# A change to a kernel

A Trainium2 kernel in Tile for eight cores. Each change is traced through the code before it is run; then its result is given, and at the end why.

## The inputs

From the reference program:

~~~python
D_MODEL = 1024
BATCH = 1
SEQ = 128
DEPTH = 1
DEC_BATCH = 1
DEC_SEQ = 1024
PAST_LEN = 128
GRID_W = 64
N_FOURIER_GROUPS = 4
FOURIER_GROUP = D_MODEL // 8
D_FOURIER = N_FOURIER_GROUPS * FOURIER_GROUP
N_HEADS = 8
QK_NOPE = D_MODEL // 16
QK_ROPE = D_MODEL // 32
V_DIM = D_MODEL // 16
Q_RANK = D_MODEL // 4
KV_RANK = D_MODEL // 8
D_ATTN = N_HEADS * V_DIM
ROPE_THETA = 10000.0
EPS = 1e-6
Q_BLOCK = 128
SPLITS = (D_FOURIER, D_FOURIER, Q_RANK, KV_RANK, QK_ROPE, D_ATTN, D_MODEL, D_MODEL)
D_IN = 2 * D_FOURIER + Q_RANK + KV_RANK + QK_ROPE + D_ATTN + 2 * D_MODEL
kernel_name = 'fnet_mla_gated_hybrid_dit_step'
_drawn_inputs = setup_float32
def setup_float32(seed: int = 0) -> dict:
    key = jax.random.key(0)
    ks = jax.random.split(key, 20)
    f32 = jnp.float32
    def nrm(k, shape, scale=1.0):
        return jax.random.normal(k, shape, dtype=f32) * scale
    return {
        'x_prompt': nrm(ks[0], (BATCH, SEQ, D_MODEL)),
        'x_sample': nrm(ks[1], (DEC_BATCH, DEC_SEQ, D_MODEL)),
        'cache_ckv': nrm(ks[2], (DEC_BATCH, DEPTH, PAST_LEN, KV_RANK)),
        'cache_krope': nrm(ks[3], (DEC_BATCH, DEPTH, PAST_LEN, QK_ROPE)),
        'c': nrm(ks[4], (DEC_BATCH, D_MODEL)),
        'c_ctx': nrm(ks[5], (D_MODEL,)),
        'w_ada': nrm(ks[6], (DEPTH, D_MODEL, 3 * D_MODEL), 0.5 * D_MODEL ** -0.5),
        'b_ada': nrm(ks[7], (DEPTH, 3 * D_MODEL), 0.02),
        'w_in': nrm(ks[8], (DEPTH, D_MODEL, D_IN), D_MODEL ** -0.5),
        'q_norm_g': 1.0 + nrm(ks[9], (DEPTH, Q_RANK), 0.02),
        'w_uq': nrm(ks[10], (DEPTH, Q_RANK, N_HEADS * (QK_NOPE + QK_ROPE)), Q_RANK ** -0.5),
        'kv_norm_g': 1.0 + nrm(ks[11], (DEPTH, KV_RANK), 0.02),
        'w_ukv': nrm(ks[12], (DEPTH, KV_RANK, N_HEADS * (QK_NOPE + V_DIM)), KV_RANK ** -0.5),
        'w_f_out': nrm(ks[13], (DEPTH, D_FOURIER, D_MODEL), D_FOURIER ** -0.5),
        'w_a_out': nrm(ks[14], (DEPTH, D_ATTN, D_MODEL), D_ATTN ** -0.5),
        'w_out': nrm(ks[15], (DEPTH, D_MODEL, D_MODEL), D_MODEL ** -0.5),
        'final_norm_g': 1.0 + nrm(ks[16], (D_MODEL,), 0.02),
    }
def setup_float32(seed=0):
    import zlib
    import numpy as np
    out = dict(_drawn_inputs(seed))
    spreads = {}
    factors = {'cache_ckv': 8.0,
     'cache_krope': 8.0,
     'q_norm_g': 8.0,
     'w_uq': 3.951,
     'final_norm_g': 2.857}
    for name, (base, spread) in spreads.items():
        noise = np.random.default_rng([zlib.crc32(name.encode()), seed]).standard_normal(out[name].shape)
        drawn = base * np.exp(spread * noise) if base else spread * noise
        out[name] = __import__('jax').numpy.asarray(drawn.astype(out[name].dtype))
    for name, factor in factors.items():
        out[name] = (out[name] * factor).astype(out[name].dtype)
    return out
def setup_inputs():
    return {k: jnp.asarray(v).astype(jnp.bfloat16) for k, v in setup_float32(0).items()}
~~~

## The kernel

This version passes the check below.

~~~python
import numpy as np
import concourse.bass as bass
import concourse.tile as tile
from concourse import mybir
from concourse.libnrt import PhysicalAddress
from concourse.kernels.custom_comms.operand import get_peer_info
ALLC = ("core_a", "core_b", "hbm")
G = [list(range(8))]
F32 = mybir.dt.float32
F16 = mybir.dt.float16
BF = mybir.dt.bfloat16
AF = mybir.ActivationFunctionType
ALU = mybir.AluOpType
EPS = 1e-6
QSCALE = 96.0 ** -0.5
def input_shard_spec():
    return {
        "x_prompt": (None, ALLC, None),
        "x_sample": (None, ALLC, None),
        "w_ada": (None, None, ALLC),
        "b_ada": (None, ALLC),
        "w_ukv": (None, None, ("core_a", "core_b")),
    }
def _tables():
    f16 = np.float16
    ident = np.eye(128)
    a = np.arange(128)
    ang = 2 * np.pi * np.outer(a, a) / 128
    til = np.zeros((128, 128))
    for (d, c0, g) in ((0, 8, -1.0), (8, 0, 1.0), (16, 24, -1.0), (24, 16, 1.0)):
        for i in range(8):
            til[96 + c0 + i, d + i] = g
    cst = np.concatenate([ident, til, np.cos(ang), np.sin(ang)], 1).astype(f16)
    n = np.arange(1024)
    row, col = n // 64, n % 64
    inv = 10000.0 ** (-np.arange(0, 16, 2) / 16)
    ar, ac = row[:, None] * inv, col[:, None] * inv
    an = np.concatenate([ar, ar, ac, ac], -1)
    cos, sin = np.cos(an).T, np.sin(an).T
    rope = np.zeros((8, 128, 144), np.float32)
    for r in range(8):
        for p in range(2):
            t = 128 * r + 2 * np.arange(64) + p
            c0 = p * 64
            rope[r, 0:32, c0:c0 + 64] = cos[:, t]
            rope[r, 32:64, c0:c0 + 64] = sin[:, t]
        rope[r, 0:32, 128:144] = 1.0
        rope[r, 64:128] = rope[r, 0:64] * QSCALE
    loc = np.concatenate([2 * np.arange(64), 2 * np.arange(64) + 1])
    seq = np.zeros((2, 128, 2, 4, 512), f16)
    pr = np.zeros((2, 128, 2, 64), f16)
    tp = np.arange(128)
    for p in range(2):
        k = 2 * np.arange(512) + p
        for r in range(4):
            th = 2 * np.pi * ((np.outer(128 * r + loc, k)) % 1024) / 1024
            seq[p, :, 0, r] = np.cos(th)
            seq[p, :, 1, r] = -np.sin(th)
        kp = 2 * np.arange(64) + p
        th = 2 * np.pi * (np.outer(tp, kp) % 128) / 128
        pr[p, :, 0] = np.cos(th)
        pr[p, :, 1] = -np.sin(th)
    sg = np.ones((8, 128, 1), np.float32)
    sg[1::2] = -1.0
    sel = np.zeros((8, 128, 8), np.float32)
    for r in range(8):
        sel[r, :, r] = 1.0
    rs = np.concatenate([rope, sg, sel], 2)
    tab = np.concatenate([pr.reshape(2, 128, 128), seq.reshape(2, 128, 4096)], 2)
    return cst, rs, tab
def _chip(arm):
    base = arm.logical - arm.logical % 8
    cores = [PhysicalAddress(arm.pa.node_id, arm.pa.rid, pnc) for pnc in range(8)]
    return arm.logical % 8, {q.to_logical() - base: q for q in cores}
def kernel(tc, ins, outs):
    nc = tc.nc
    cst_n, rs_n, tab_n = _tables()
    cst_d = nc.inline_tensor(cst_n, name="cst_tab")
    rs_d = nc.inline_tensor(rs_n, name="rope_tab")
    tab_d = nc.inline_tensor(tab_n, name="seq_tab")
    V, A, P, T = nc.vector, nc.scalar, nc.gpsimd, nc.tensor
    from contextlib import ExitStack
    with ExitStack() as st:
        sb = st.enter_context(tc.sbuf_pool(name="sb", bufs=1))
        wk = st.enter_context(tc.sbuf_pool(name="wk", bufs=2))
        pmm = st.enter_context(tc.psum_pool(name="pmm", bufs=2))
        psm = st.enter_context(tc.psum_pool(name="psm", bufs=3))
        pst = st.enter_context(tc.psum_pool(name="pst", bufs=2))
        po = st.enter_context(tc.psum_pool(name="po", bufs=1))
        st.enter_context(tc.manual_schedule())
        def mm(dt=F32, n=512):
            return pmm.tile([128, n], dt, name="mm", tag="mm")
        def m2(dt=F32, n=512):
            return psm.tile([128, n], dt, name="m2", tag="ps")
        def pi(ap):
            return ap.rearrange("q (p i) -> q p i", p=2)
        def ip(ap):
            return ap.rearrange("q (i p) -> q p i", p=2)
        modA = sb.tile([128, 8, 6], F32, name="modA")
        ckvA = sb.tile([128, 8, 144], F16, name="ckvA")
        K = [sb.tile([128, 8, 144], F16, name=f"K{a}") for a in range(2)]
        Kc = [sb.tile([128, 128], F16, name=f"Kc{a}") for a in range(2)]
        Qs = sb.tile([128, 2, 8, 64], F16, name="Qs")
        Qp = sb.tile([128, 2, 8, 8], F16, name="Qp")
        uR = sb.tile([128, 8, 144], BF, name="uR")
        XR = sb.tile([128, 8, 144], BF, name="XR")
        H = sb.tile([128, 2, 8, 160], F16, name="H")
        Mr = sb.tile([128, 8, 144], BF, name="Mr")
        yA = [sb.tile([128, 8, 256], BF, name=f"yA{h}") for h in range(4)]
        yP = sb.tile([128, 8, 129], F32, name="yP")
        xpA = sb.tile([16, 8, 128], BF, name="xpA")
        mgpA = sb.tile([128, 8, 8, 16], BF, name="mgpA")
        hT = H[:, 0]
        cc = st.enter_context(tc.collective(replica_groups=G, shared_outs=[xpA[:], modA[:], ckvA[:], K[0][0:96], K[1][0:96], Qs[0:96], Qp[0:96], uR[:], XR[:], H[:, 1], Mr[:], mgpA[:], *[t[:] for t in yA], yP[:]], sems=18))
        S = list(cc.sems)
        def gather(out, in_, pat, a2a=False):
            s = S.pop(0)
            inc = cc.remote_dma_broadcast_einops(out, in_, remote_sem=s, **({"rearrange": pat} if a2a else {"repeat": pat}))
            cc.wait_inc(s, inc, acquire=[out])
        def to_peer(out, in_):
            s = S.pop(0)
            for arm in tc.SwitchCoreId([mybir.EngineType.Pool], n=128):
                r, chip = _chip(arm)
                i = get_peer_info(arm.pa, chip[r ^ 1])
                cc.remote_dma(out, in_, remote_sem=s, pid=i.peer_pid, routing_id=i.peer_routing_id, dma_engine_mask=i.peer_dma_mask)
                cc.wait_inc(s, bin(i.peer_dma_mask).count("1"), acquire=[out])
        def to_root(first, pairs):
            ss_ = [S.pop(0) for _ in range(1 + len(pairs))]
            for arm in tc.SwitchCoreId([mybir.EngineType.Pool], n=128):
                r, chip = _chip(arm)
                i = get_peer_info(arm.pa, chip[0])
                mask = {n: bin(get_peer_info(q, chip[0]).peer_dma_mask).count("1") for n, q in chip.items()}
                for k, (s, (out, in_)) in enumerate(zip(ss_, [first] + pairs)):
                    if r or k == 0:
                        cc.remote_dma(out[:, r, :], in_, remote_sem=s, pid=i.peer_pid, routing_id=i.peer_routing_id, dma_engine_mask=i.peer_dma_mask)
                    if r == 0:
                        cc.wait_inc(s, sum(c for n, c in mask.items() if n or k == 0), acquire=[out])
        hist = []
        def sync_dep(a, b):
            tc.add_manual_dep(a.ins, b.ins.name, mybir.DependencyInfo(mybir.DependencyClass.Sync, mybir.DependencyReason.DATA), reason="pace")
        def load(out, in_, lag=2, after=None):
            d = nc.sync.dma_start(out=out, in_=in_)
            if lag and len(hist) >= lag:
                sync_dep(d, hist[-lag])
            if after is not None:
                sync_dep(d, after)
            hist.append(d)
        winv = ins["w_in"][0].rearrange("(k p) n -> p k n", p=128)
        def wtile(name, n, tag=None):
            return sb.tile([128, 8, n], BF, name=name, tag=tag or name)
        xt = sb.tile([128, 1024], BF, name="xt")
        xp = sb.tile([128, 128], BF, name="xp")
        cs = sb.tile([128, 2, 8], BF, name="cs")
        wada = sb.tile([128, 8, 384], BF, name="wada", tag="wada")
        bada = sb.tile([128, 3], BF, name="bada")
        cst = sb.tile([128, 512], F16, name="cst")
        nc.scalar.dma_start(out=cs[:, 0, :], in_=ins["c"][0].rearrange("(p k) -> p k", k=8))
        nc.scalar.dma_start(out=cs[:, 1, :], in_=ins["c_ctx"].rearrange("(p k) -> p k", k=8))
        A.preload_act_table_set("natural_log_exp_and_others")
        wadav = ins["w_ada"][0].rearrange("(p k) n -> p k n", k=8)
        nc.sync.dma_start(out=wada[:, 0:4, :], in_=wadav[:, 0:4, :])
        nc.sync.dma_start(out=xp[:], in_=ins["x_prompt"][0].rearrange("t (k d) -> (t k) d", k=8))
        nc.sync.dma_start(out=xt[:], in_=ins["x_sample"][0])
        nc.sync.dma_start(out=wada[:, 4:8, :], in_=wadav[:, 4:8, :])
        nc.sync.dma_start(out=bada[:], in_=ins["b_ada"][0].rearrange("(i m) -> m i", i=3))
        nc.sync.dma_start(out=cst[:, 0:256], in_=cst_d[:, 0:256])
        ident, dftc = cst[:, 0:128], cst[:, 256:512]
        wlr = wtile("wlr", 416)
        load(wlr[:, 0:4, :], winv[:, 0:4, 1024:1440], 0)
        pid = nc.sync.partition_id()
        par = nc.sync.snap(pid % 2)
        onc = sb.tile([128, 2, 128], BF, name="onc")
        wrm = sb.tile([128, 512], BF, name="wrm")
        epsT = sb.tile([128, 1], F32, name="epsT")
        ss = sb.tile([128, 2], F32, name="ss")
        nm = sb.tile([128, 2, 5], F16, name="nm")
        Vt = sb.tile([128, 10, 2, 65], BF, name="Vt")
        V.memset(wrm[:], 1.0)
        V.memset(epsT[:], EPS)
        blk = sb.tile([128, 128], F32, name="blk")
        P.memset(blk[:], 1.0)
        for base, a, b in ((0, -8, 1), (7, 8, -1)):
            P.affine_select(blk[:].rearrange("p (g i) -> p g i", i=8), blk[:].rearrange("p (g i) -> p g i", i=8), pattern=[[a, 16], [0, 8]], compare_op=ALU.is_ge, fill=0.0, base=base, channel_multiplier=b)
        P.memset(H[:, 0, :, 144:160], 0.0)
        P.memset(yP[:], 0.0)
        def warm(n):
            pw_ = po.tile([128, 512], F32, name="pwarm", tag="pr")
            for _ in range(n):
                T.matmul(pw_[:], wrm[:, 0:128], wrm[:], start=True, stop=True)
        warm(8)
        ex = sb.tile([128, 2, 8], F32, name="ex")
        A.activation(ex[:], cs[:], AF.Exp, scale=-1.0)
        V.tensor_scalar(ex[:], ex[:], 1.0, None, ALU.add)
        V.reciprocal(ex[:], ex[:])
        sc16 = sb.tile([128, 8, 2], F16, name="sc16")
        V.tensor_tensor(sc16[:].rearrange("p k c -> p c k"), ex[:], cs[:], ALU.mult)
        V.memset(onc[:, 0], 1.0 / 128)
        V.memset(onc[:, 1], 1.0 / 256)
        V.memset(nm[:], 0.0)
        P.memset(Vt[:, :, :, 64:65], 1.0)
        one2 = 2.0 ** -7 * (1 + 0x3C00 / 2.0 ** 23)
        def rows(t, v):
            ap = t[96:97] if v else t[96:128]
            if len(ap.shape) > 2:
                ap = ap.rearrange("p r c -> p (r c)") if len(ap.shape) == 3 else ap.rearrange("p a r c -> p (a r c)")
            P.memset(ap.bitcast(F32), one2 if v else 0.0)
        for t in (Qs, Qp, K[0], Kc[0], K[1], Kc[1]):
            rows(t, 0)
        for t in (K[0], Kc[0], K[1], Kc[1]):
            rows(t, 1)
        junk = sb.tile([128, 1024], BF, name="junk")
        rs = sb.tile([128, 2], F32, name="rs")
        A.activation(junk[:, 0:128], xp[:], AF.Square, accum_out=ss[:, 1:2])
        A.activation(junk[:], xt[:], AF.Square, accum_out=ss[:, 0:1])
        rsa = A.activation(rs[:, 0:1], ss[:, 0:1], AF.Ln, scale=1.0 / 1024, bias=epsT[:])
        A.activation(rs[:, 0:1], rs[:, 0:1], AF.Exp, scale=-0.5)
        xhp = sb.tile([128, 128], F16, name="xhp")
        pss = pst.tile([128, 512], F32, name="pss", tag="s2")
        T.matmul(pss[:, 0:1], blk[:], ss[:, 1:2], start=True, stop=True)
        A.activation(rs[:, 1:2], pss[:, 0:1], AF.Ln, scale=1.0 / 1024, bias=epsT[:])
        A.activation(rs[:, 1:2], rs[:, 1:2], AF.Exp, scale=-0.5)
        pa = mm()
        for kh in range(2):
            for i in range(3):
                for k in range(4 * kh, 4 * kh + 4):
                    T.matmul(pa[:, 2 * i:2 * i + 2], wada[:, k, i * 128:(i + 1) * 128], sc16[:, k, :], start=(k == 0 and i == 0), stop=(k == 7), skip_group_check=True)
            if kh == 0:
                warm(1)
        mods = sb.tile([128, 3, 2], F32, name="mods")
        madd = V.tensor_tensor(mods[:], pa[:, 0:6].rearrange("p (i c) -> p i c", c=2), bada[:].unsqueeze(2).broadcast_to([128, 3, 2]), ALU.add)
        gather(modA[:], mods[:].rearrange("p i c -> p (i c)"), "R p f -> S p R f")
        xh = sb.tile([128, 1024], F16, name="xh", tag="xh")
        for h in range(2):
            V.tensor_scalar(xh[:, 512 * h:512 * h + 512], xt[:, 512 * h:512 * h + 512], rs[:, 0:1], None, ALU.mult)
        rs_t = sb.tile([128, 153], F32, name="rs_t")
        load(wlr[:, 4:8, :], winv[:, 4:8, 1024:1440], 0, rsa)
        load(rs_t[:], rs_d[bass.ds(pid, 1)].rearrange("a p c -> (a p) c"), 0)
        rope, sg, sel = rs_t[:, 0:144], rs_t[:, 144:145], rs_t[:, 145:153]
        kg = sb.tile([128, 3], BF, name="kg")
        nc.sync.dma_start(out=kg[:, 0:1], in_=ins["kv_norm_g"][0].rearrange("(k p) -> p k", p=128))
        nc.sync.dma_start(out=kg[:, 1:3], in_=ins["q_norm_g"][0].rearrange("(k p) -> p k", p=128))
        wu = wtile("wu", 512)
        def load_w(t, c0, lag=2, step=None, after=None, hs=(0, 1)):
            for h in hs:
                if step is None:
                    src = winv[:, :, c0 + 256 * h:c0 + 256 * h + 256]
                else:
                    src = winv[:, :, bass.ds(nc.sync.snap(par * step + c0 + 256 * h), 256)]
                load(t[:, :, 256 * h:256 * h + 256], src, lag, after)
        load_w(wu, 0, 0, None, None, (0,))
        wuq = sb.tile([128, 2, 8, 96], BF, name="wuq", tag="wuq")
        load(wuq[:], ins["w_uq"][0].rearrange("(k p) (h e) -> p k h e", p=128, h=8), 0)
        wz = wtile("wz", 512)
        wg = [wtile(f"wg{i}", 512) for i in range(2)]
        load_w(wz, 512, 0, 928, None, (0,))
        cch = sb.tile([128, 160], BF, name="cch")
        nc.sync.dma_start(out=cch[:, 0:128], in_=ins["cache_ckv"][0, 0])
        nc.sync.dma_start(out=cch[:, 128:160], in_=ins["cache_krope"][0, 0])
        wukv = sb.tile([128, 2, 128], BF, name="wukv")
        nc.sync.dma_start(out=wukv[:], in_=ins["w_ukv"][0].rearrange("p (a e) -> p a e", a=2))
        nc.sync.dma_start(out=cst[:, 256:512], in_=cst_d[:, 256:512])
        tab = sb.tile([128, 4224], F16, name="tab")
        tabv = tab_d[bass.ds(par, 1)].rearrange("a p c -> (a p) c")
        prt = tab[:, 0:128].rearrange("p (a b) -> p a b", a=2)
        seq = tab[:, 128:4224].rearrange("p (a b c) -> p a b c", a=2, b=4)
        wfa = sb.tile([128, 4, 1024], BF, name="wfa")
        def load_fa(name):
            nc.sync.dma_start(out=wfa[:], in_=ins[name][0].rearrange("(k p) n -> p k n", p=128))
        gB = sb.tile([128, 1024], BF, name="gB", tag="wada")
        wop = sb.tile([128, 8, 128], BF, name="wop", tag="wlr")
        xps = sb.tile([16, 8, 128], BF, name="xps", tag="wuq")
        xpc = sb.tile([128, 128], BF, name="xpc")
        gPo = sb.tile([128, 128], BF, name="gPo")
        wo = sb.tile([128, 8, 1024], BF, name="wo")
        wov = ins["w_out"][0].rearrange("(k p) n -> p k n", p=128)
        pts = []
        for h in range(2):
            pt = mm(F16, 512)
            pv = pt[:].rearrange("p (k c) -> p k c", k=4)
            pts.append(pv)
            for k in range(4):
                d0 = (2 * k + h) * 128
                T.transpose(pv[:, k, :], xh[:, d0:d0 + 128], ident)
        ptp = pst.tile([128, 1024], F16, name="ptp", tag="s2")
        V.tensor_scalar(xhp[:], xp[:], rs[:, 1:2], None, ALU.mult)
        T.transpose(ptp[:, 0:128], xhp[:], ident)
        warm(4)
        mv = modA[:].rearrange("p r (i c) -> p (r i) c", c=2)
        sc1 = sb.tile([128, 8, 2], F32, name="sc1")
        V.tensor_scalar(sc1[:], mv[:, 8:16, :], 1.0, None, ALU.add)
        tpm = sb.tile([128, 8, 16], F32, name="tpm", tag="tpm")
        V.tensor_tensor(tpm[:], ptp[:, 0:128].rearrange("q (t k) -> q k t", k=8), sc1[:, :, 1:2].broadcast_to([128, 8, 16]), ALU.mult)
        V.tensor_tensor(hT[:, :, 128:144].rearrange("q k (p i) -> q k p i", p=2), tpm[:].rearrange("q k (i p) -> q k p i", p=2),
                        mv[:, 0:8, 1:2].unsqueeze(3).broadcast_to([128, 8, 2, 8]), ALU.add)
        for kk in range(8):
            pv = pts[kk % 2][:, kk // 2]
            if kk % 2 == 0:
                hv = V.tensor_scalar(pi(hT[:, kk, 0:128]), ip(pv), sc1[:, kk, 0:1], mv[:, kk, 0:1], ALU.mult, ALU.add)
            else:
                A.activation(pi(hT[:, kk, 0:128]), ip(pv), AF.Identity, scale=sc1[:, kk, 0:1], bias=mv[:, kk, 0:1])
        gBc = sb.tile([128, 8, 128], F16, name="gBc", tag="gBc")
        gRow = sb.tile([128, 1024], F16, name="gRow", tag="xh")
        def g_bc(h):
            P.tensor_scalar(gBc[:, 4 * h:4 * h + 4], mv[:, 16 + 4 * h:20 + 4 * h, 0:1].broadcast_to([128, 4, 128]), 0.5, None, ALU.mult)
        g_bc(0)
        to_peer(H[:, 1], H[:, 0])
        g_bc(1)
        wr = sb.tile([128, 2, 8, 128], BF, name="wr")
        for (d, s) in ((104, 64), (120, 80)):
            P.tensor_copy(wr[:, :, :, d:d + 8], wuq[:, :, :, s:s + 8])
        kgf = sb.tile([128, 3], F32, name="kgf")
        wkv = sb.tile([128, 2, 2, 64], BF, name="wkv")
        wk_ap = wkv[:, 0].rearrange("c a e -> c (a e)")
        wv_ap = wkv[:, 1].rearrange("c a e -> c (a e)")
        c16 = sb.tile([128, 160], F16, name="c16")
        cT = sb.tile([128, 128], F16, name="cT")
        pl = m2()
        pk = m2()
        KO = (1, 0, 3, 2, 5, 4, 7, 6)
        for k in KO:
            for g, c0 in ((0, 256), (1, 0), (2, 128)):
                T.matmul(pl[:, 144 * g:144 * g + 144], wlr[:, k, c0:c0 + 128], hT[:, k, 0:144], start=(k == 1 and g == 0), stop=(k == 6), skip_group_check=True)
        for k in KO:
            T.matmul(pk[:, 0:144], wlr[:, k, 288:416], hT[:, k, 0:144], start=(k == 1), stop=(k == 6))
        sq = sb.tile([128, 432], BF, name="sq")
        A.activation(sq[:, 144:432], pl[:, 144:432], AF.Square)
        A.activation(sq[:, 0:144], pl[:, 0:144], AF.Square)
        krs = sb.tile([32, 144], F16, name="krs")
        kr0 = sb.tile([128, 144], F16, name="kr0", tag="kr0")
        kt1 = sb.tile([32, 144], F32, name="kt1")
        kt2 = sb.tile([32, 144], F32, name="kt2")
        V.tensor_copy(kr0[96:128], pk[96:128, 0:144])
        V.tensor_copy(kgf[:], kg[:])
        V.tensor_tensor(kt1[:], pk[96:128, 0:144], rope[0:32, :], ALU.mult)
        uS = sb.tile([128, 4, 2, 144], BF, name="uS")
        def u_part(h):
            pu = mm()
            for t in range(2):
                g = 2 * h + t
                for k in range(8):
                    T.matmul(pu[:, t * 144:(t + 1) * 144], wu[:, k, g * 128:(g + 1) * 128], hT[:, k, 0:144], start=(k == 0), stop=(k == 7))
            return pu
        def u_evac(h, pu):
            A.copy(uS[:, 2 * h:2 * h + 2, 0, :], pu[:, 0:288].rearrange("p (a c) -> p a c", a=2))
            P.tensor_copy(uS[:, 2 * h:2 * h + 2, 1, :], uS[:, 2 * h:2 * h + 2, 0, :])
        pn = pst.tile([128, 512], F32, name="pn", tag="s2")
        pn2 = m2()
        pr_ = pst.tile([128, 512], F32, name="pr_", tag="s2")
        T.matmul(pn[:, 144:288], onc[:, 1], sq[:, 144:288], start=True, stop=False)
        T.matmul(pn[:, 144:288], onc[:, 1], sq[:, 288:432], start=False, stop=True)
        T.matmul(pn2[:, 0:144], onc[:, 0], sq[:, 0:144], start=True, stop=True)
        pu0 = u_part(0)
        T.matmul(pr_[0:32, 0:144], cst[96:128, 128:160], kr0[96:128], start=True, stop=True)
        rl = sb.tile([128, 288], F32, name="rl", tag="rl")
        A.activation(rl[:, 144:288], pn[:, 144:288], AF.Ln, bias=epsT[:])
        A.activation(rl[:, 144:288], rl[:, 144:288], AF.Exp, scale=-0.5)
        A.activation(rl[:, 0:144], pn2[:, 0:144], AF.Ln, bias=epsT[:])
        A.activation(rl[:, 0:144], rl[:, 0:144], AF.Exp, scale=-0.5)
        for (d, s) in ((96, 72), (112, 88)):
            A.activation(wr[:, :, :, d:d + 8], wuq[:, :, :, s:s + 8], AF.Copy, scale=-1.0)
        u_evac(0, pu0)
        A.preload_act_table_set("exp_and_others")
        ckvn = sb.tile([128, 144], F16, name="ckvn")
        cqn = sb.tile([128, 2, 144], F16, name="cqn")
        for t in range(2):
            V.scalar_tensor_tensor(cqn[:, t, :], pl[:, 144 * (t + 1):144 * (t + 2)], kgf[:, t + 1:t + 2], rl[:, 144:288], ALU.mult, ALU.mult)
        for h in range(2):
            V.tensor_copy(wr[:, :, 4 * h:4 * h + 4, 0:96], wuq[:, :, 4 * h:4 * h + 4, :])
        kvn = V.scalar_tensor_tensor(ckvn[:], pl[:, 0:144], kgf[:, 0:1], rl[:, 0:144], ALU.mult, ALU.mult)
        V.tensor_tensor(kt2[:], pr_[0:32, 0:144], rope[32:64, :], ALU.mult)
        krl = V.tensor_tensor(krs[:], kt1[:], kt2[:], ALU.add)
        gather(ckvA[:], ckvn[:], "R q c -> S q R c")
        gather(K[0][64:96], krs[:], "R q c -> S q R c")
        gather(K[1][64:96], krs[:], "R q c -> S q R c")
        load_w(wz, 512, 0, 928, krl, (1,))
        qs = sb.tile([96, 8, 2, 64], F16, name="qs")
        qsp = sb.tile([96, 8, 2, 8], F16, name="qsp")
        def sp(ap):
            return ap[:, :, 0:128].rearrange("q a (p i) -> q a p i", p=2)
        def prm(ap):
            return ap[:, :, 128:144].rearrange("q a (p i) -> q a p i", p=2)
        pqs = []
        for j in range(4):
            pq = mm() if j == 0 else (pst.tile([128, 512], F32, name="pq", tag="s2") if j < 3 else m2())
            for a in range(2):
                for k in range(2):
                    T.matmul(pq[:, a * 144:(a + 1) * 144], wr[:, k, 2 * j + a, :], cqn[:, k, :], start=(k == 0), stop=(k == 1))
            pqs.append(pq[:, 0:288].rearrange("p (a c) -> p a c", a=2))
        pgr = []
        for h in range(2):
            pg = m2()
            for k in range(4):
                T.matmul(pg[:, k * 128:(k + 1) * 128], gBc[:, 4 * h + k, :], ident, start=True, stop=True)
            pgr.append(pg)
        qts = [sb.tile([128, 2, 144], F16, name=f"qt{j}") for j in range(4)]
        qt2 = [sb.tile([96, 2, 144], F16, name=f"qu{j}") for j in range(4)]
        def q_mult(j):
            V.tensor_tensor(qts[j][64:128], pqs[j][64:128], rope[64:128, :].unsqueeze(1).broadcast_to([64, 2, 144]), ALU.mult)
        qlast = [None]
        def q_rest(j):
            qo = qs[:, 2 * j:2 * j + 2].rearrange("q p a i -> q a p i")
            qpo = qsp[:, 2 * j:2 * j + 2].rearrange("q p a i -> q a p i")
            (A.copy, P.tensor_copy, A.copy, V.tensor_copy)[j](qt2[j][64:96], qts[j][96:128])
            A.activation(qo[0:64], sp(pqs[j][0:64]), AF.Copy, scale=QSCALE)
            A.activation(qpo[0:64], prm(pqs[j][0:64]), AF.Copy, scale=QSCALE)
            qlast[:] = [V.tensor_tensor(qo[64:96], sp(qts[j][64:96]), sp(qt2[j][64:96]), ALU.add)]
            P.tensor_tensor(qpo[64:96], prm(qts[j][64:96]), prm(qt2[j][64:96]), ALU.add)
        q_mult(0)
        for j in range(4):
            if j < 3:
                q_mult(j + 1)
            q_rest(j)
            if j == 2:
                P.tensor_copy(c16[:], cch[:])
        load_w(wu, 0, 0, None, qlast[0], (1,))
        load_w(wg[0], 1952, 0, 1024, qlast[0], (0,))
        load(xps[:], ins["x_prompt"][0].rearrange("t (s c) -> t s c", s=8), 0)
        load_w(wg[0], 1952, 3, 1024, None, (1,))
        load_w(wg[1], 2464, 2, 1024)
        for (c0, c1) in ((0, 2176), (2176, 4224)):
            load(tab[:, c0:c1], tabv[:, c0:c1])
        with tc.If(par == 0) as cmp:
            load_fa("w_f_out")
        with cmp.Else():
            load_fa("w_a_out")
        for h in range(4):
            load(wo[:, 2 * h:2 * h + 2, :], wov[:, 2 * h:2 * h + 2, :])
        load(wop[:], ins["w_out"][0].rearrange("(k p) (r n) -> r p k n", p=128, r=8)[bass.ds(pid, 1)].rearrange("a p k n -> (a p) k n"))
        load(gPo[:], ins["final_norm_g"].rearrange("(r n) -> r n", r=8)[bass.ds(pid, 1)].broadcast_to([128, 128]))
        load(gB[:], ins["final_norm_g"][:].unsqueeze(0).broadcast_to([128, 1024]))
        gather(Qs[0:96], qs[:], "R q S a i -> S q a R i", a2a=True)
        gather(Qp[0:96], qsp[:], "R q S a i -> S q a R i", a2a=True)
        gPc = sb.tile([128, 8], F32, name="gPc")
        gps = sb.tile([128, 1], F32, name="gps")
        sz = sb.tile([128, 4, 2, 144], BF, name="sz")
        tg = sb.tile([128, 8, 2, 144], F16, name="tg")
        hx = [H[:, :, k, 0:144] for k in range(8)]
        def fillers():
            for g in range(4):
                pz = mm()
                for k in range(8):
                    T.matmul(pz[:, 0:288], wz[:, k, g * 128:(g + 1) * 128], hx[k], start=(k == 0), stop=(k == 7))
                tz = wk.tile([128, 288], F32, name="tz")
                A.activation(tz[:], pz[:, 0:288], AF.Tanh, scale=0.5)
                zc = wk.tile([128, 288], BF, name="zc")
                A.copy(zc[:], pz[:, 0:288])
                P.tensor_scalar(tz[:], tz[:], 1.0, None, ALU.add)
                P.tensor_tensor(sz[:, g].rearrange("p o c -> p (o c)"), tz[:], zc[:], ALU.mult)
                yield
            for g in range(8):
                pg = mm()
                for k in range(8):
                    T.matmul(pg[:, 0:288], wg[g // 4][:, k, (g % 4) * 128:(g % 4 + 1) * 128], hx[k], start=(k == 0), stop=(k == 7))
                A.activation(tg[:, g].rearrange("p o c -> p (o c)"), pg[:, 0:288], AF.Tanh, scale=0.5)
                yield
        fl = fillers()
        def fill(n=1):
            for _ in range(n):
                next(fl, None)
        V.tensor_copy(wkv[:].rearrange("c t a e -> c a t e"), wukv[:].rearrange("c a (t e) -> c a t e", t=2))
        cp = sb.tile([128, 8, 8, 2], F16, name="cp")
        V.tensor_copy(cp[:], ckvA[:, :, 128:144].rearrange("c r (p i) -> c r i p", p=2))
        V.tensor_copy(gRow[:, 512:1024], pgr[1][:])
        ckf = ckvA[:].rearrange("c r i -> c (r i)")
        def k_mm(n):
            pkk = m2() if n else pst.tile([128, 512], F32, name="pkk", tag="s2")
            T.matmul(pkk[:, 0:384], wk_ap, ckf[:, n * 384:(n + 1) * 384], start=True, stop=True)
            return pkk
        def k_ev(n, pkk):
            for a in range(2):
                dst, src = K[a][0:64].rearrange("c r i -> c (r i)")[:, n * 384:(n + 1) * 384], pkk[64 * a:64 * a + 64, 0:384]
                (A.copy if n == 1 else V.tensor_copy)(dst, src)
        fill(1)
        A.copy(gRow[:, 0:512], pgr[0][:])
        fill(1)
        kb0 = k_mm(0)
        pc = po.tile([128, 256], F16, name="pc", tag="pr")
        T.transpose(pc[:, 0:128], c16[:, 0:128], ident)
        T.transpose(pc[0:32, 128:256], c16[:, 128:160], ident)
        V.tensor_copy(cT[:], pc[:, 0:128])
        for a in range(2):
            A.copy(Kc[a][64:96, :], pc[0:32, 128:256])
        k_ev(0, kb0)
        k_ev(1, k_mm(1))
        pkc = m2()
        T.matmul(pkc[:, 0:128], wk_ap, cT[:], start=True, stop=True)
        V.tensor_copy(Kc[0][0:64, :], pkc[0:64, 0:128])
        V.tensor_copy(Kc[1][0:64, :], pkc[64:128, 0:128])
        fill(1)
        k_ev(2, k_mm(2))
        kp = [sb.tile([128, 8, 8, 2], F16, name=f"kp{a}") for a in range(2)]
        for a in range(2):
            V.tensor_copy(kp[a][:], K[a][:, :, 128:144].rearrange("c r (p i) -> c r i p", p=2))
        vs = [ckvA[:, r, 0:128] for r in range(8)] + [cT[:], cp[:].rearrange("c r i p -> c (r i p)")]
        for n in range(0, 10, 4):
            pvv = pst.tile([128, 512], F32, name="pvv", tag="s2") if n < 8 else po.tile([128, 512], F32, name="pvv", tag="pr")
            m = min(4, 10 - n)
            for t in range(m):
                T.matmul(pvv[:, t * 128:(t + 1) * 128], vs[n + t], wv_ap, start=True, stop=True)
            (V.tensor_copy if n == 4 else A.copy)(Vt[:, n:n + m, :, 0:64], pvv[:, 0:m * 128].rearrange("p (t a e) -> p t a e", t=m, a=2))
        fill(1)
        Xs = sb.tile([128, 8, 144], BF, name="Xs")
        Xv = Xs[:].rearrange("c (i b) (o t) -> c i b o t", b=2, o=2)
        on = sb.tile([128, 4, 2, 64], F16, name="on")
        onp = sb.tile([64, 2, 64], F16, name="onp")
        QA = [Qs[:, a].rearrange("q r i -> q (r i)") for a in range(2)]
        QP = [Qp[:, a].rearrange("q r i -> q (r i)") for a in range(2)]
        mxs = sb.tile([128, 2, 4, 3], F32, name="mxs")
        KP = [kp[a][:].rearrange("c r i p -> c (r i p)") for a in range(2)]
        UN = [(a, f) for a in range(2) for f in range(2)]
        AX = mybir.AxisListType.X
        def max_step(u, s):
            a, f = UN[u]
            ps = m2()
            if s == 0:
                for t in range(2):
                    q0 = (2 * f + t) * 128
                    T.matmul(ps[:, t * 128:(t + 1) * 128], QA[a][:, q0:q0 + 128], Kc[a][:], start=True, stop=True)
                if f == 0:
                    T.matmul(ps[0:64, 256:384], QP[a][:], KP[a], start=True, stop=True)
                V.tensor_reduce(mxs[:, a, 2 * f:2 * f + 2, 2:3], ps[:, 0:256].rearrange("p (t k) -> p t k", t=2), AX, ALU.max)
                if f == 0:
                    V.tensor_reduce(nm[0:64, a, 4:5], ps[0:64, 256:384], AX, ALU.max, negate=True)
            else:
                t, n = 2 * f + (s - 1) // 2, (s - 1) % 2
                T.matmul(ps[:], QA[a][:, t * 128:(t + 1) * 128], K[a][:, 4 * n:4 * n + 4, 0:128], start=True, stop=True)
                V.tensor_reduce(mxs[:, a, t, n:n + 1], ps[:], AX, ALU.max)
                if s == 4:
                    V.tensor_reduce(nm[:, a, 2 * f:2 * f + 2], mxs[:, a, 2 * f:2 * f + 2, :], AX, ALU.max, negate=True)
        def row(u):
            a, f = UN[u]
            prow = m2(F16, 384)
            for t in range(2):
                T.transpose(prow[0:1, t * 128:(t + 1) * 128], nm[:, a, 2 * f + t:2 * f + t + 1], ident)
            if f == 0:
                T.transpose(prow[0:1, 256:384], nm[:, a, 4:5], ident)
            A.copy(QA[a][96:97, 256 * f:256 * f + 256], prow[0:1, 0:256])
            if f == 0:
                A.copy(QP[a][96:97], prow[0:1, 256:320])
        pov = [None, None]
        pes = {}
        def s_step(u, s):
            a, f = UN[u]
            if f == 0 and s == 0:
                pov[a] = po.tile([128, 5, 65], F32, name="pov", tag="pr")
            pe = wk.tile([128, 512], BF, name="pe", bufs=4)
            s2 = pst.tile([128, 512], F32, name="s2", tag="s2")
            q = QA[a][:, 256 * f:256 * f + 256]
            if s < 4:
                n = 512
                for j in range(2):
                    T.matmul(s2[:, 256 * j:256 * j + 256], K[a][:, 2 * s + j, 0:128], q, start=True, stop=True)
            else:
                n = 256 if f else 320
                T.matmul(s2[:, 0:256], Kc[a][:], q, start=True, stop=True)
                if f == 0:
                    T.matmul(s2[:, 256:320], KP[a], QP[a], start=True, stop=True)
            A.activation(pe[:, 0:n], s2[:, 0:n], AF.Exp)
            pes[u, s] = pe
        def p_v(u, s):
            a, f = UN[u]
            pe = pes.pop((u, s))
            for j in range(2 if s < 4 else 1):
                kt = 2 * s + j
                for t in range(2):
                    T.matmul(pov[a][:, 2 * f + t, :], pe[:, 256 * j + t * 128:256 * j + (t + 1) * 128], Vt[:, kt, a, :], start=(u % 2 == 0 and kt == 0 and t == 0), stop=(kt == 8), skip_group_check=True)
            if s == 4 and f == 0:
                T.matmul(pov[a][0:64, 4, :], pe[:, 256:320], Vt[:, 9, a, :], start=False, stop=True, skip_group_check=True)
        def norm_o(a):
            rc = wk.tile([128, 5], F32, name="rc")
            p_ = pov[a]
            V.reciprocal(rc[:, 0:4].unsqueeze(2), p_[:, 0:4, 64:65])
            V.reciprocal(rc[0:64, 4:5], p_[0:64, 4, 64:65])
            V.scalar_tensor_tensor(on[:, :, a, :], p_[:, 0:4, 0:64], 0.5, rc[:, 0:4].unsqueeze(2).broadcast_to([128, 4, 64]), ALU.mult, ALU.mult)
            V.tensor_scalar(onp[:, a, :], p_[0:64, 4, 0:64], rc[0:64, 4:5], 0.5, ALU.mult, ALU.mult)
        uc = sb.tile([128, 4, 128], F16, name="uc", tag="rl")
        up = sb.tile([128, 8, 8, 2], F16, name="up")
        ud = sb.tile([128, 5, 256], F16, name="ud")
        def dft_c(n, m):
            pd = mm()
            for t in range(m):
                l = uc[:, n + t] if n + t < 4 else up[:].rearrange("c r i p -> c (r i p)")
                T.matmul(pd[:, t * 256:(t + 1) * 256], l, dftc, start=True, stop=True)
            V.tensor_copy(ud[:, n:n + m, :], pd[:, 0:m * 256].rearrange("p (t f) -> p t f", t=m))
        wog = sb.tile([128, 8, 1024], BF, name="wog")
        def w_gate(k):
            V.tensor_tensor(wog[:, k, :], wo[:, k, :], gRow[:], ALU.mult)
        scl = 0.5 / float(np.sqrt(1024 * 128.0))
        pfs = []
        def pf_part(cs2):
            if cs2 == 0:
                pfs.append(m2())
            for r in range(4):
                T.matmul(pfs[0][:], ud[:, r, cs2 * 128:(cs2 + 1) * 128], seq[:, cs2, r, :], start=(cs2 == 0 and r == 0), stop=(cs2 == 1 and r == 3))
        def pf_out():
            A.activation(Xv[:, :, 0, :, 0:64], pfs[0][:].rearrange("c (i o t) -> c i o t", i=4, o=2), AF.Copy, scale=scl)
            pfp = m2()
            for cs2 in range(2):
                T.matmul(pfp[:, 0:64], ud[:, 4, cs2 * 128:(cs2 + 1) * 128], prt[:, cs2, :], start=(cs2 == 0), stop=(cs2 == 1))
            A.activation(Xv[:, :, 0, :, 64:72], pfp[:, 0:64].rearrange("c (i o t) -> c i o t", i=4, o=2), AF.Copy, scale=0.5 / 128.0)
        steps = [(u, s) for u in range(4) for s in range(5)]
        EX, LAG, PV = {}, 7, 2
        for i in range(21 + LAG + PV):
            if i in (6, 21):
                row((i - 6) // 5)
            if i < 20:
                max_step(*steps[i])
            elif i < 23:
                dft_c(*((0, 2), (2, 2), (4, 1))[i - 20])
            elif i == 27:
                fill()
            elif i in (24, 25):
                pf_part(i - 24)
            elif i == 26:
                pf_out()
            if i == 1:
                u_evac(1, u_part(1))
            if i == 1:
                gather(uR[:], uS[:].rearrange("c g p i -> c (g p) i"), "R c S i -> S c R i", a2a=True)
                gather(xpA[:], xps[:], "R t S c -> S t R c", a2a=True)
                for r in range(8):
                    load(xpc[16 * r:16 * r + 16, :], xpA[:, r, :], 0)
            if i == 4:
                P.tensor_tensor(gPc[:], mv[:, 16:24, 1], sel, ALU.mult)
                P.tensor_scalar(gPc[:], gPc[:], 0.5, None, ALU.mult)
            if i in (3, 5, 20):
                fill()
            if i == 8:
                P.tensor_scalar(uc[:], uR[:, 4:8, 0:128], sg[:, 0:1], None, ALU.mult)
                P.tensor_tensor(uc[:], uc[:], uR[:, 0:4, 0:128], ALU.add)
                P.tensor_copy(up[:], uR[:, :, 128:144].rearrange("c r (p i) -> c r i p", p=2))
            if i == 22:
                V.tensor_reduce(gps[:], gPc[:], AX, ALU.add)
            if 20 < i < 29:
                w_gate(i - 21)
            if i in (11, 16):
                row((i - 6) // 5)
            if 0 <= i - LAG < 20:
                s_step(*steps[i - LAG])
            j = i - LAG - PV - (i > 18)
            if i != 19 and 0 <= j < 20:
                p_v(*steps[j])
                if j == 9:
                    norm_o(0)
        norm_o(1)
        fill(1)
        pA = m2(F16, 576)
        for t in range(4):
            T.transpose(pA[:, t * 128:(t + 1) * 128], on[:, t].rearrange("q a e -> q (a e)"), ident)
        T.transpose(pA[:, 512:576], onp[:].rearrange("q a e -> q (a e)"), ident[0:64, 0:64])
        pAs = pA[:, 0:512].rearrange("c (i o t) -> c i o t", i=4, o=2)
        pAp = pA[:, 512:576].rearrange("c (i o t) -> c i o t", i=4, o=2)
        for o in range(2):
            V.tensor_copy(Xv[:, :, 1, o, 0:64], pAs[:, :, 1 - o, :])
            V.tensor_copy(Xv[:, :, 1, o, 64:72], pAp[:, :, 1 - o, :])
        gather(XR[:], Xs[:], "R c S i -> S c R i", a2a=True)
        fill(100)
        A.preload_act_table_set("natural_log_exp_and_others")
        Xm = sb.tile([128, 4, 2, 144], BF, name="Xm")
        M = sb.tile([128, 2, 8, 144], BF, name="M")
        mg = sb.tile([128, 8, 128], BF, name="mg")
        mgp = sb.tile([128, 8, 16], BF, name="mgp")
        def mg_add(k):
            V.tensor_tensor(mg[:, k:k + 2].rearrange("c k (i p) -> c k p i", p=2), M[:, 0, k:k + 2, 0:128].rearrange("c k (p i) -> c k p i", p=2),
                            Mr[:, k:k + 2, 0:128].rearrange("c k (p i) -> c k p i", p=2), ALU.add)
        def mgp_add(k):
            P.tensor_tensor(mgp[:, k:k + 4], M[:, 0, k:k + 4, 128:144], Mr[:, k:k + 4, 128:144], ALU.add)
        for o in range(2):
            for c0, n, t0 in ((0, 64, 0), (128, 8, 64)):
                V.tensor_tensor(Xm[:, :, o, c0:c0 + 2 * n].rearrange("c g (p i) -> c g p i", p=2),
                                XR[:, :, o * 72 + t0:o * 72 + t0 + n].rearrange("c (g p) i -> c g p i", p=2),
                                sz[:, :, o, c0:c0 + 2 * n].rearrange("c g (p i) -> c g p i", p=2), ALU.mult)
        for n in range(8):
            py = mm() if n % 2 else pst.tile([128, 512], F32, name="py", tag="s2")
            for k in range(4):
                T.matmul(py[:, 0:288], wfa[:, k, n * 128:(n + 1) * 128], Xm[:, k].rearrange("c o t -> c (o t)"), start=(k == 0), stop=(k == 3))
            V.scalar_tensor_tensor(M[:, :, n, :], tg[:, n], 1.0, py[:, 0:288].rearrange("p (o c) -> p o c", o=2), ALU.add, ALU.mult)
            if n % 4 == 3:
                to_peer(Mr[:, n - 3:n + 1], M[:, 1, n - 3:n + 1])
            if n == 6:
                mg_add(0)
        pws = [m2(), m2(), m2()]
        PW = [pws[0][:], pws[1][:, 0:256], pws[2][:, 0:256]]
        WC = ((0, 512), (512, 768), (768, 1024))
        for h in range(3):
            T.matmul(PW[h], ident, xt[:, WC[h][0]:WC[h][1]], start=True, stop=False)
        mgp_add(0)
        mg_add(2)
        mgp_add(4)
        mg_add(4)
        mg_add(6)
        gather(mgpA[:].rearrange("q r k t -> q r (k t)"), mgp[:].rearrange("q k t -> q (k t)"), "R q c -> S q R c")
        s3 = sb.tile([128, 4], F32, name="s3")
        r3 = sb.tile([128, 4], F32, name="r3")
        pp = po.tile([128, 8, 16], F32, name="pp", tag="pr")
        def w_main(kh, h, k0=None, k1=None):
            for k in range(4 * kh if k0 is None else k0, 4 * kh + 4 if k1 is None else k1):
                T.matmul(PW[h], mg[:, k, :], wog[:, k, WC[h][0]:WC[h][1]], start=False, stop=(k == 7))
        ppx = pst.tile([128, 512], F32, name="ppx", tag="s2")
        oT = sb.tile([128, 128], F16, name="oT", tag="kr0")
        zp = sb.tile([128, 129], F32, name="zp", tag="tpm")
        yt = sb.tile([128, 1024], BF, name="yt", tag="gBc")
        ys = [yt[:, 256 * h:256 * h + 256] for h in range(4)]
        for h in range(3):
            w_main(0, h)
        T.matmul(ppx[:, 0:128], ident, xpc[:], start=True, stop=False)
        w_main(1, 0)
        for k in range(8):
            T.matmul(pp[:], wop[:, k, :], mgpA[:, :, k, :], start=(k == 0), stop=(k == 7))
        V.tensor_scalar(oT[:].rearrange("q (r i p) -> q r p i", r=8, p=2), pp[:].rearrange("q r (p i) -> q r p i", p=2), gps[:], None, ALU.mult)
        w_main(1, 1)
        T.matmul(ppx[:, 0:128], oT[:], ident, start=False, stop=True)
        w_main(1, 2)
        A.activation(junk[:, 0:512], PW[0], AF.Square, accum_out=s3[:, 0:1])
        A.activation(junk[:, 768:1024], PW[1], AF.Square, accum_out=s3[:, 2:3])
        V.tensor_scalar(r3[:, 0:1], s3[:, 0:1], 1.0 / 1024, EPS, ALU.mult, ALU.add)
        V.tensor_tensor(zp[:, 0:128], ppx[:, 0:128], gPo[:], ALU.mult)
        V.scalar_tensor_tensor(r3[:, 0:1], s3[:, 2:3], 1.0 / 1024, r3[:, 0:1], ALU.mult, ALU.add)
        A.activation(junk[:, 512:640], ppx[:, 0:128], AF.Square, accum_out=zp[:, 128:129])
        A.activation(junk[:, 640:896], PW[2], AF.Square, accum_out=s3[:, 1:2])
        A.activation(r3[:, 1:2], s3[:, 1:2], AF.Ln, scale=1.0 / 1024, bias=r3[:, 0:1])
        A.activation(r3[:, 1:2], r3[:, 1:2], AF.Exp, scale=-0.5)
        pso = mm(F16, 256)
        T.transpose(pso[:, 0:128], cp[:].rearrange("c r i p -> c (r i p)"), ident)
        T.transpose(pso[:, 128:160], kp[0][64:96].rearrange("c r i p -> c (r i p)"), ident[64:96, 64:96])
        sto = sb.tile([128, 160], BF, name="sto")
        V.tensor_copy(sto[:], pso[:, 0:160])
        nc.sync.dma_start(out=outs[2][0, 0], in_=sto[:, 0:128])
        nc.sync.dma_start(out=outs[3][0, 0], in_=sto[:, 128:160])
        for h in range(4):
            src = PW[0][:, 256 * h:256 * h + 256] if h < 2 else PW[h - 1]
            V.scalar_tensor_tensor(ys[h], src, r3[:, 1:2], gB[:, 256 * h:256 * h + 256], ALU.mult, ALU.mult)
        to_root((yP[:], zp[:]), [(yA[h][:], ys[h]) for h in range(4)])
        A.activation(junk[:, 0:8], yP[:, :, 128:129].rearrange("t r o -> t (r o)"), AF.Copy, accum_out=r3[:, 2:3])
        A.activation(r3[:, 3:4], r3[:, 2:3], AF.Ln, scale=1.0 / 1024, bias=epsT[:])
        A.activation(r3[:, 3:4], r3[:, 3:4], AF.Exp, scale=-0.5)
        jv, yv = junk[:].rearrange("t (r d) -> t r d", r=8), yP[:, :, 0:128]
        V.tensor_scalar(jv[:, 4:8], yv[:, 4:8], r3[:, 3:4], None, ALU.mult)
        A.activation(jv[:, 0:4], yv[:, 0:4], AF.Copy, scale=r3[:, 3:4])
        o1 = outs[1][0].rearrange("(r t) d -> t r d", r=8)
        with tc.If(pid == 0):
            for h in range(2):
                nc.sync.dma_start(out=o1[:, 0, 512 * h:512 * h + 512], in_=yt[:, 512 * h:512 * h + 512])
            for h in range(2):
                nc.sync.dma_start(out=outs[0][0][:, 512 * h:512 * h + 512], in_=junk[:, 512 * h:512 * h + 512])
            for h in range(4):
                nc.sync.dma_start(out=o1[:, 1:8, 256 * h:256 * h + 256], in_=yA[h][:, 1:8, :])
~~~

## The check

Each version is built for the chip and then run in the instruction-level simulator with its race detector on. The run must end, and the outputs must be finite and agree with the reference within bounds. A version can fail by a data race, a semaphore race, a deadlock, NaN or inf, wrong values, a read of memory that it has not written, or a refusal by the build. The simulator fills memory that was never written with NaN and refuses most reads of bytes that still belong to an earlier tile. Tile gives a tile its slot at its first write; tiles of one tag take their slots in the order in which the code first writes them, while other ready work may be reordered; a deadlock over slots is found when the kernel is built. The race detector takes semaphore waits and drains, with what follows from them, as order. Queue order serves between TensorE's matmuls and transposes, except in the row-tile case below; on another engine it does not order a compute instruction's write after an earlier compute instruction's read, whatever the distance. It also counts as data races, when nothing orders them, two engines on one PSUM bank and 32-partition quadrant, reads included; two matmuls from different row tiles of one tiling mode into one bank and quadrant; and two Pool instructions in which different Q7 cores both read or both write the same 16 partitions, the cores being counted from each operand's start partition. A wait on an engine's compute instruction covers its earlier compute instructions. Most reads of SBUF or PSUM bytes last written under another tensor's name are refused, padding included.

## Change 1, to the kernel above

~~~diff
--- before.py
+++ after.py
@@ -107,11 +107,11 @@
         H = sb.tile([128, 2, 8, 160], F16, name="H")
         Mr = sb.tile([128, 8, 144], BF, name="Mr")
         yA = [sb.tile([128, 8, 256], BF, name=f"yA{h}") for h in range(4)]
-        yP = sb.tile([128, 8, 129], F32, name="yP")
+        yP = sb.tile([128, 8, 130], BF, name="yP")
         xpA = sb.tile([16, 8, 128], BF, name="xpA")
         mgpA = sb.tile([128, 8, 8, 16], BF, name="mgpA")
         hT = H[:, 0]
-        cc = st.enter_context(tc.collective(replica_groups=G, shared_outs=[xpA[:], modA[:], ckvA[:], K[0][0:96], K[1][0:96], Qs[0:96], Qp[0:96], uR[:], XR[:], H[:, 1], Mr[:], mgpA[:], *[t[:] for t in yA], yP[:]], sems=18))
+        cc = st.enter_context(tc.collective(replica_groups=G, shared_outs=[xpA[:], modA[:], ckvA[:], K[0][0:96], K[1][0:96], Qs[0:96], Qp[0:96], uR[:], XR[:], H[:, 1], Mr[:], mgpA[:], *[t[:] for t in yA], yP[:]], sems=19))
         S = list(cc.sems)
         def gather(out, in_, pat, a2a=False):
             s = S.pop(0)
@@ -698,7 +698,7 @@
                 T.matmul(PW[h], mg[:, k, :], wog[:, k, WC[h][0]:WC[h][1]], start=False, stop=(k == 7))
         ppx = pst.tile([128, 512], F32, name="ppx", tag="s2")
         oT = sb.tile([128, 128], F16, name="oT", tag="kr0")
-        zp = sb.tile([128, 129], F32, name="zp", tag="tpm")
+        zp = sb.tile([128, 130], BF, name="zp", tag="tpm")
         yt = sb.tile([128, 1024], BF, name="yt", tag="gBc")
         ys = [yt[:, 256 * h:256 * h + 256] for h in range(4)]
         for h in range(3):
@@ -716,7 +716,7 @@
         V.tensor_scalar(r3[:, 0:1], s3[:, 0:1], 1.0 / 1024, EPS, ALU.mult, ALU.add)
         V.tensor_tensor(zp[:, 0:128], ppx[:, 0:128], gPo[:], ALU.mult)
         V.scalar_tensor_tensor(r3[:, 0:1], s3[:, 2:3], 1.0 / 1024, r3[:, 0:1], ALU.mult, ALU.add)
-        A.activation(junk[:, 512:640], ppx[:, 0:128], AF.Square, accum_out=zp[:, 128:129])
+        A.activation(junk[:, 512:640], ppx[:, 0:128], AF.Square, accum_out=zp[:, 128:130].bitcast(F32))
         A.activation(junk[:, 640:896], PW[2], AF.Square, accum_out=s3[:, 1:2])
         A.activation(r3[:, 1:2], s3[:, 1:2], AF.Ln, scale=1.0 / 1024, bias=r3[:, 0:1])
         A.activation(r3[:, 1:2], r3[:, 1:2], AF.Exp, scale=-0.5)
@@ -730,18 +730,20 @@
         for h in range(4):
             src = PW[0][:, 256 * h:256 * h + 256] if h < 2 else PW[h - 1]
             V.scalar_tensor_tensor(ys[h], src, r3[:, 1:2], gB[:, 256 * h:256 * h + 256], ALU.mult, ALU.mult)
-        to_root((yP[:], zp[:]), [(yA[h][:], ys[h]) for h in range(4)])
-        A.activation(junk[:, 0:8], yP[:, :, 128:129].rearrange("t r o -> t (r o)"), AF.Copy, accum_out=r3[:, 2:3])
+        to_root((yP[:], zp[:]), [(yA[0][64 * e:64 * e + 64], ys[0][64 * e:64 * e + 64]) for e in range(2)] + [(yA[h][:], ys[h]) for h in range(1, 4)])
+        A.activation(junk[:, 0:8], yP[:, :, 128:130].bitcast(F32).rearrange("t r o -> t (r o)"), AF.Copy, accum_out=r3[:, 2:3])
         A.activation(r3[:, 3:4], r3[:, 2:3], AF.Ln, scale=1.0 / 1024, bias=epsT[:])
         A.activation(r3[:, 3:4], r3[:, 3:4], AF.Exp, scale=-0.5)
         jv, yv = junk[:].rearrange("t (r d) -> t r d", r=8), yP[:, :, 0:128]
-        V.tensor_scalar(jv[:, 4:8], yv[:, 4:8], r3[:, 3:4], None, ALU.mult)
-        A.activation(jv[:, 0:4], yv[:, 0:4], AF.Copy, scale=r3[:, 3:4])
+        V.tensor_scalar(jv[:, 3:8], yv[:, 3:8], r3[:, 3:4], None, ALU.mult)
+        A.activation(jv[:, 0:3], yv[:, 0:3], AF.Copy, scale=r3[:, 3:4])
         o1 = outs[1][0].rearrange("(r t) d -> t r d", r=8)
         with tc.If(pid == 0):
             for h in range(2):
                 nc.sync.dma_start(out=o1[:, 0, 512 * h:512 * h + 512], in_=yt[:, 512 * h:512 * h + 512])
-            for h in range(2):
-                nc.sync.dma_start(out=outs[0][0][:, 512 * h:512 * h + 512], in_=junk[:, 512 * h:512 * h + 512])
-            for h in range(4):
+            for c0, c1 in ((0, 384), (384, 1024)):
+                nc.sync.dma_start(out=outs[0][0][:, c0:c1], in_=junk[:, c0:c1])
+            for e in range(2):
+                nc.sync.dma_start(out=o1[64 * e:64 * e + 64, 1:8, 0:256], in_=yA[0][64 * e:64 * e + 64, 1:8, :])
+            for h in range(1, 4):
                 nc.sync.dma_start(out=o1[:, 1:8, 256 * h:256 * h + 256], in_=yA[h][:, 1:8, :])
~~~

### Trace

1. The diff in order.
   - `yP` goes from `[128, 8, 129]` F32 to `[128, 8, 130]` BF.
   - `sems` goes from 18 to 19.
   - `zp` goes from `[128, 129]` F32 to `[128, 130]` BF, still on tag `tpm`.
   - The `accum_out` of the `ppx` Square becomes `zp[:, 128:130].bitcast(F32)`.
   - `to_root` sends `yA[0]` as two partition halves, giving five pairs.
   - The sum over `yP` reads `yP[:, :, 128:130].bitcast(F32)`.
   - The final scaling splits at slab 3, not 4.
   - The prompt stores split at column 384, and the `yA[0]` store is in two halves.

2. Are 19 semaphores the right number? `gather` pops one for each of modA, ckvA, K[0], K[1], Qs, Qp, uR, xpA, XR and mgpA: 10. `to_peer` pops one for H and one each at n = 3 and n = 7: 3. `to_root` pops `1 + len(pairs)`, formerly 5, which makes 18. Now `pairs` has 2 + 3 = 5 entries, so 6 pops and 19 in all. `S.pop(0)` never meets an empty list, and no semaphore serves two transfers.

3. Do the root's waits still match their increments? For k = 0 all eight cores send, the root included, and the wait sums `mask` over all n. For k = 1..5 only `if r` sends, and the sum takes `if n`. Trip k = 1 sends `yA[0][0:64]`, k = 2 sends `yA[0][64:128]`, and k = 5 sends `yA[3]`. Each has its own `s`. A half transfer has 64 partitions, and its engines are those of `dma_engine_mask=i.peer_dma_mask`. The mask comes from `get_peer_info` and not from the rows moved, so the halving does not by itself lower the engine count. Non-roots wait for nothing here, so no cycle of waits is added.

4. Shapes and indices of the halves: `yA[0][64 * e:64 * e + 64]` is `[64, 8, 256]`, so `out[:, r, :]` is `[64, 256]`, against `ys[0][64 * e:64 * e + 64]`, also `[64, 256]`. Source and destination lie on the same partitions. e = 0 covers 0..63 and e = 1 covers 64..127, so the two together are the old transfer. `shared_outs` still names all of `yA[0]`. The stores read `[64e:64e+64, 1:8, :]`, which cores 1..7 write. Column r = 0 is never read, since sample row block 0 comes from `yt`. The acquire of each half stands before the `If` in the code.

5. Alignment of the packed F32. In `zp`, element 128 of a 2-byte dtype is at byte 256, a multiple of 4. In `yP`, a row is 260 bytes, so slab r has its sum at 260r + 256: 256 for r = 0, 1036 for r = 3, 2076 for r = 7. All are multiples of 4. The view `[128, 8, 2]` BF becomes `[128, 8, 1]` F32 with a step of 65 words: 130 is even and the inner pair is dense, so the cast is expressible. `"t r o -> t (r o)"` then gives eight elements at step 65, the same form as the former step 129. The partition step stays one row of the tensor.

6. Could the accumulator be refused as low precision? The operand is a 4-byte F32 view in SBUF and the Square's main output is still `junk`, so the sum is accumulated and kept in F32. `r3[:, 2:3]` is F32 as well.

7. Is every byte of `zp` written before the send? `V.tensor_tensor(zp[:, 0:128], ppx[:, 0:128], gPo[:], ALU.mult)` fills bytes 0..255 and the accumulator fills 256..259: 260 of 260. Both write under the name `zp`. Tag `tpm` held `tpm`, 8 x 16 x 4 = 512 bytes, whose last reader is the hT addition early on. `zp` fits, and its first write stands long after it.

8. `yP`: `P.memset(yP[:], 0.0)` covers 8 x 130 elements, so on a non-root the F32 view reads 0.0 and `Ln` gets `epsT`, finite. On the root all eight slabs come over semaphore k = 0, with the wait acquiring `yP[:]` before the reads. SBUF shrinks: `yP` from 4128 to 2080 bytes per partition.

9. Does a BF transport damage the F32 sum? Source and destination dtypes are equal, so the transfer is a plain copy with no cast. The low half of a sum, seen as BF, is an arbitrary 16-bit pattern. One in 256 such patterns has all exponent bits set; 128 x 8 sums give about four NaN or inf patterns on the root. Does any arithmetic read those as BF? `yv` is `yP[:, :, 0:128]`, which leaves elements 128 and 129 out, and the only other reader uses the F32 view. No printed compute reads them as BF. Whether a simulator would test the elements a copy moves cannot be read from the code; it stays a residual risk.

10. Values: `zp[:, 0:128]` is now rounded to BF before the scaling, and `junk` rounds again to BF. That is one extra relative error of at most 2^-8 on the prompt output, while the sum of squares comes from `ppx` unrounded. The formula is unchanged, and the error is of the size of the output's own rounding.

11. Final scaling: `V` writes `jv[:, 3:8]`, columns 384..1023; `A` writes `jv[:, 0:3]`, columns 0..383. Earlier, ACT used ranges of `junk` as dumps, among them `junk[:, 512:896]` and `[:, 0:8]`. V's write after those is a cross-engine pair that Tile orders through its access history. The stores take 0..383 and 384..1023, one producer each, and together all 1024 columns. `r3[:, 3:4]` is ready before both by the same tracking.

12. `ppx` is read by V and then by ACT from one bank, as lines that the diff leaves in place apart from the destinations; Tile serializes a bank's pair of engines. The dtype change in SBUF adds no PSUM access.

13. Weighing: semaphore counts, slices, alignment and byte coverage all close. The riskiest new access is the F32 sum carried in two BF elements, closed by `yP[:, :, 128:130].bitcast(F32)` being its only arithmetic reader. A finiteness test on moved BF elements would be the first failure, and nothing printed shows one. A pass is expected.

Verdict before the run: it passes the check (chance of passing: 71 in 100).

### Result

The version produced NaN or inf.

~~~text
concourse.bass_interp.WorkerFailure: Worker process crashed during simulation: 3 (exit code 1), 4 (exit code 1), 6 (exit code 1), 8 (exit code 1)
Worker 3 raised bass_rust.NonfiniteError: zp_1901 has 1 nan elements, 0.006009615384615385%
(The other workers' errors are in this exception's `raised`, and on stderr.)
~~~

## Trying a fix

Steps 9 and 13 found this. The message's 0.006009615384615385% is one element of `zp`'s 128 x 130: a BF view of half an F32 sum sent by `to_root`. The patch gives both tiles F32 as dtype, with BF views only over the 128 data elements, whose pairs read as finite F32.

~~~diff
--- before.py
+++ after.py
@@ -108,5 +108,5 @@
         Mr = sb.tile([128, 8, 144], BF, name="Mr")
         yA = [sb.tile([128, 8, 256], BF, name=f"yA{h}") for h in range(4)]
-        yP = sb.tile([128, 8, 130], BF, name="yP")
+        yP = sb.tile([128, 8, 65], F32, name="yP")
         xpA = sb.tile([16, 8, 128], BF, name="xpA")
         mgpA = sb.tile([128, 8, 8, 16], BF, name="mgpA")
@@ -699,5 +699,5 @@
         ppx = pst.tile([128, 512], F32, name="ppx", tag="s2")
         oT = sb.tile([128, 128], F16, name="oT", tag="kr0")
-        zp = sb.tile([128, 130], BF, name="zp", tag="tpm")
+        zp = sb.tile([128, 65], F32, name="zp", tag="tpm")
         yt = sb.tile([128, 1024], BF, name="yt", tag="gBc")
         ys = [yt[:, 256 * h:256 * h + 256] for h in range(4)]
@@ -715,7 +715,7 @@
         A.activation(junk[:, 768:1024], PW[1], AF.Square, accum_out=s3[:, 2:3])
         V.tensor_scalar(r3[:, 0:1], s3[:, 0:1], 1.0 / 1024, EPS, ALU.mult, ALU.add)
-        V.tensor_tensor(zp[:, 0:128], ppx[:, 0:128], gPo[:], ALU.mult)
+        V.tensor_tensor(zp[:, 0:64].bitcast(BF), ppx[:, 0:128], gPo[:], ALU.mult)
         V.scalar_tensor_tensor(r3[:, 0:1], s3[:, 2:3], 1.0 / 1024, r3[:, 0:1], ALU.mult, ALU.add)
-        A.activation(junk[:, 512:640], ppx[:, 0:128], AF.Square, accum_out=zp[:, 128:130].bitcast(F32))
+        A.activation(junk[:, 512:640], ppx[:, 0:128], AF.Square, accum_out=zp[:, 64:65])
         A.activation(junk[:, 640:896], PW[2], AF.Square, accum_out=s3[:, 1:2])
         A.activation(r3[:, 1:2], s3[:, 1:2], AF.Ln, scale=1.0 / 1024, bias=r3[:, 0:1])
@@ -732,8 +732,8 @@
             V.scalar_tensor_tensor(ys[h], src, r3[:, 1:2], gB[:, 256 * h:256 * h + 256], ALU.mult, ALU.mult)
         to_root((yP[:], zp[:]), [(yA[0][64 * e:64 * e + 64], ys[0][64 * e:64 * e + 64]) for e in range(2)] + [(yA[h][:], ys[h]) for h in range(1, 4)])
-        A.activation(junk[:, 0:8], yP[:, :, 128:130].bitcast(F32).rearrange("t r o -> t (r o)"), AF.Copy, accum_out=r3[:, 2:3])
+        A.activation(junk[:, 0:8], yP[:, :, 64:65].rearrange("t r o -> t (r o)"), AF.Copy, accum_out=r3[:, 2:3])
         A.activation(r3[:, 3:4], r3[:, 2:3], AF.Ln, scale=1.0 / 1024, bias=epsT[:])
         A.activation(r3[:, 3:4], r3[:, 3:4], AF.Exp, scale=-0.5)
-        jv, yv = junk[:].rearrange("t (r d) -> t r d", r=8), yP[:, :, 0:128]
+        jv, yv = junk[:].rearrange("t (r d) -> t r d", r=8), yP[:, :, 0:64].bitcast(BF)
         V.tensor_scalar(jv[:, 3:8], yv[:, 3:8], r3[:, 3:4], None, ALU.mult)
         A.activation(jv[:, 0:3], yv[:, 0:3], AF.Copy, scale=r3[:, 3:4])
~~~

The copy now moves 65 F32 elements: 64 pairs of finite BF values, whose upper half gives a finite F32 exponent, and the finite sum. Bytes per row stay 260, semaphores stay 19, and the split transfers are kept. The new risk is the cast from a wide tile to a narrow view, a direction the kernel has not used before, and the halves of `yA[0]`, which the stopped run may not have judged. Chance of passing: 85 in 100.

The patched version passed the check.

The pass fits that the failure came from BF elements of `zp` that held half of a sum. The patch only quiets the check: the same 260 bytes per row are sent and read, though it was not run on a chip. It gives up no part of the change and changes `yP` alike; neither tile was tried alone. Steps 9 and 13 named this risk, but they did not find the failure, since they still expected a pass. The message names the tile and no instruction, but its percentage counts all 128 x 130 BF elements, which of the accesses to `zp` only the send of `zp[:]` covers, so the test fell at the send.

## Why change 1 failed

The check names NaN or inf as a failure and does not confine it to the outputs, and its message counts elements of an intermediate tile. They were counted in BF, which was both the dtype of `zp` and that of the sent `zp[:]`. Before the change both were F32, so no sum was read in halves.

On a chip the send is a plain copy between equal dtypes and the sum is read back as F32, so by the printed code only the checker objects.

The trace in hindsight. Step 9 computed the deciding rate, one pattern in 256, and then asked only "Does any arithmetic read those as BF?", leaving the test of moved elements as "a residual risk". It counted on the root alone. The `zp` of every core holds 128 low halves before anything arrives there, about 0.5 of them NaN or inf, so one core shows at least one with a chance near 39 %.

Step 13 then said that "nothing printed shows one". The check lists NaN or inf among the failures without limiting it to outputs, so an intermediate BF tile could be in scope. If it is, some core among eight shows a nonfinite element with a chance of about 98 %, so a stated 71 % for a pass leaves that reading at most about 30 %, a weight that the trace never argued for. The safe layout, F32 tiles with a BF view over the payload as in the patched version, cost no bytes.

The other counts hold on recounting: 19 semaphores, 260 bytes per row, 4128 to 2080 bytes for `yP`.

To carry over. When a change packs an F32 value into a tile declared BF, count how often its low half reads as NaN or inf, since this simulator may judge a tile's elements in that dtype; declaring the tile F32 and viewing a finite BF payload through a bitcast kept every element finite here.
